# Moving the mLSTM convolution outputs and decay-weight tiles from the shared slab pool to the mixer-stage pool

A Trainium2 kernel in Tile, reviewed for correctness before it was run.

## The reference

~~~python
import jax
import jax.numpy as jnp
from jax import lax
import numpy as np
D_MODEL = 1024
BATCH = 1
SEQ = 256
DEPTH = 1
DEC_BATCH = 1
DEC_SEQ = 256
PAST_LEN = 128
N_HEADS_GLA = 4
DV_GLA = D_MODEL // N_HEADS_GLA
DK_GLA = DV_GLA // 2
GLA_LOWRANK = 16
GLA_TAU = 16.0
N_HEADS_ML = 4
DV_ML = D_MODEL // N_HEADS_ML
DK_ML = DV_ML // 2
CONV_W = 3
D_FF = 2816
CHUNK = 64
EPS = 1e-6
GLA_QK = N_HEADS_GLA * DK_GLA
GLA_V = N_HEADS_GLA * DV_GLA
ML_QK = N_HEADS_ML * DK_ML
ML_V = N_HEADS_ML * DV_ML
IN_SIZES = (GLA_QK, GLA_QK, GLA_V, GLA_V, 2 * GLA_LOWRANK, 2 * ML_QK, ML_V, ML_V, 4 * N_HEADS_ML, D_MODEL, D_MODEL)
IN_OFFSETS = tuple(int(o) for o in np.cumsum(IN_SIZES)[:-1])
D_IN = int(sum(IN_SIZES))
kernel_name = "hybrid_gla_mlstm_macaron_encoder"
def rmsnorm(x, g):
    xf = x.astype(jnp.float32)
    y = xf * lax.rsqrt(jnp.mean(xf * xf, axis=-1, keepdims=True) + EPS)
    return (y * g.astype(jnp.float32)).astype(x.dtype)
def head_rmsnorm(o, g):
    B, L, H, Dv = o.shape
    y = o * lax.rsqrt(jnp.mean(o * o, axis=-1, keepdims=True) + EPS)
    return y.reshape(B, L, H * Dv) * g.astype(jnp.float32)
def swiglu(h, w_in, w_out):
    a, g = jnp.split(h @ w_in, [D_FF], axis=-1)
    return (jax.nn.silu(a) * g) @ w_out
def to_chunks(t):
    B, L, H = t.shape[:3]
    t = t.reshape((B, L // CHUNK, CHUNK, H) + t.shape[3:])
    return jnp.moveaxis(t, (1, 3), (0, 2))
def from_chunks(t):
    t = jnp.moveaxis(t, (0, 2), (1, 3))
    B, nc, C, H = t.shape[:4]
    return t.reshape((B, nc * C, H) + t.shape[4:])
def flip(t):
    return jnp.flip(t, axis=1)
def gla_scan(q, k, v, log_a):
    qc, kc, vc, gc = (to_chunks(t) for t in (q, k, v, log_a))
    b = jnp.cumsum(gc, axis=-2)
    b_last = b[..., -1, :]
    q_in = qc * jnp.exp(b)
    k_in = kc * jnp.exp(-b)
    k_st = kc * jnp.exp(b_last[..., None, :] - b)
    mask = jnp.tril(jnp.ones((CHUNK, CHUNK), dtype=bool))
    def step(S, xs):
        qi, ki, ks, vi, bl = xs
        att = jnp.where(mask, jnp.einsum('bhtd,bhsd->bhts', qi, ki), 0.0)
        o = jnp.einsum('bhts,bhsv->bhtv', att, vi) + jnp.einsum('bhtd,bhdv->bhtv', qi, S)
        S = S * jnp.exp(bl)[..., None] + jnp.einsum('bhsd,bhsv->bhdv', ks, vi)
        return S, o
    B, _, H, DK = q.shape
    S0 = jnp.zeros((B, H, DK, v.shape[-1]), jnp.float32)
    _, o = lax.scan(step, S0, (q_in, k_in, k_st, vc, b_last))
    return from_chunks(o)
def gla_mixer(q, k, v, r, lr, w2_f, b2_f, w2_b, b2_b, g_norm):
    B, L, _ = q.shape
    f32 = jnp.float32
    qh = q.astype(f32).reshape(B, L, N_HEADS_GLA, DK_GLA) * (DK_GLA ** -0.5)
    kh = k.astype(f32).reshape(B, L, N_HEADS_GLA, DK_GLA)
    vh = v.astype(f32).reshape(B, L, N_HEADS_GLA, DV_GLA)
    lr_f, lr_b = jnp.split(lr, [GLA_LOWRANK], axis=-1)
    la_f = jax.nn.log_sigmoid((lr_f @ w2_f + b2_f).astype(f32)).reshape(B, L, N_HEADS_GLA, DK_GLA) / GLA_TAU
    la_b = jax.nn.log_sigmoid((lr_b @ w2_b + b2_b).astype(f32)).reshape(B, L, N_HEADS_GLA, DK_GLA) / GLA_TAU
    o = gla_scan(qh, kh, vh, la_f) + flip(gla_scan(flip(qh), flip(kh), flip(vh), flip(la_b)))
    return head_rmsnorm(o, g_norm) * jax.nn.silu(r.astype(f32))
def mlstm_scan(q, k, v, ig, lf):
    qc, kc, vc, ic, fc = (to_chunks(t) for t in (q, k, v, ig, lf))
    b = jnp.cumsum(fc, axis=-1)
    mask = jnp.tril(jnp.ones((CHUNK, CHUNK), dtype=bool))
    def step(carry, xs):
        Cm, n, m = carry
        qi, ki, vi, ii, bi = xs
        logD = jnp.where(mask, bi[..., :, None] - bi[..., None, :] + ii[..., None, :], -jnp.inf)
        m_inter = bi + m[..., None]
        m_t = jnp.maximum(m_inter, jnp.max(logD, axis=-1))
        Dm = jnp.exp(logD - m_t[..., None])
        w_inter = jnp.exp(m_inter - m_t)
        s = jnp.einsum('bhtd,bhsd->bhts', qi, ki) * Dm
        num = jnp.einsum('bhts,bhsv->bhtv', s, vi) + w_inter[..., None] * jnp.einsum('bhtd,bhdv->bhtv', qi, Cm)
        den = jnp.sum(s, axis=-1) + w_inter * jnp.einsum('bhtd,bhd->bht', qi, n)
        h = num / jnp.maximum(jnp.abs(den), jnp.exp(-m_t))[..., None]
        b_L = bi[..., -1]
        log_w_st = b_L[..., None] - bi + ii
        m_new = jnp.maximum(b_L + m, jnp.max(log_w_st, axis=-1))
        w_st = jnp.exp(log_w_st - m_new[..., None])
        decay = jnp.exp(b_L + m - m_new)
        Cm = decay[..., None, None] * Cm + jnp.einsum('bhs,bhsd,bhsv->bhdv', w_st, ki, vi)
        n = decay[..., None] * n + jnp.einsum('bhs,bhsd->bhd', w_st, ki)
        return (Cm, n, m_new), h
    B, _, H, DK = q.shape
    init = (jnp.zeros((B, H, DK, v.shape[-1]), jnp.float32),
            jnp.zeros((B, H, DK), jnp.float32),
            jnp.full((B, H), -jnp.inf, jnp.float32))
    _, h = lax.scan(step, init, (qc, kc, vc, ic, b))
    return from_chunks(h)
def mlstm_mixer(qk, v, o, if_pre, conv_w, conv_b, b_if, g_norm):
    B, L, _ = qk.shape
    f32 = jnp.float32
    pad = CONV_W // 2
    qkp = jnp.pad(qk, ((0, 0), (pad, pad), (0, 0)))
    conv = conv_b
    for j in range(CONV_W):
        conv = conv + qkp[:, j:j + L] * conv_w[j]
    qk_c = jax.nn.silu(conv.astype(f32))
    q, k = jnp.split(qk_c, [ML_QK], axis=-1)
    qh = q.reshape(B, L, N_HEADS_ML, DK_ML) * (DK_ML ** -0.5)
    kh = k.reshape(B, L, N_HEADS_ML, DK_ML)
    vh = v.astype(f32).reshape(B, L, N_HEADS_ML, DV_ML)
    gates = (if_pre + b_if).astype(f32).reshape(B, L, 4, N_HEADS_ML)
    ig_f, lf_f = gates[:, :, 0], jax.nn.log_sigmoid(gates[:, :, 1])
    ig_b, lf_b = gates[:, :, 2], jax.nn.log_sigmoid(gates[:, :, 3])
    h = mlstm_scan(qh, kh, vh, ig_f, lf_f) + flip(mlstm_scan(flip(qh), flip(kh), flip(vh), flip(ig_b), flip(lf_b)))
    return head_rmsnorm(h, g_norm) * jax.nn.sigmoid(o.astype(f32))
def encoder_layer(x, g_ffn1, w_ffn1_in, w_ffn1_out, g_mix, w_in, gla_w2_fwd, gla_b2_fwd, gla_w2_bwd, gla_b2_bwd,
                  gla_norm, ml_conv_w, ml_conv_b, ml_b_if, ml_norm, w_out, g_ffn2, w_ffn2_in, w_ffn2_out):
    f32 = jnp.float32
    x = x + 0.5 * swiglu(rmsnorm(x, g_ffn1), w_ffn1_in, w_ffn1_out)
    h = rmsnorm(x, g_mix)
    (gla_q, gla_k, gla_v, gla_r, gla_lr, ml_qk, ml_v, ml_o, ml_if, gate_a, gate_b) = jnp.split(h @ w_in, IN_OFFSETS, axis=-1)
    o_a = gla_mixer(gla_q, gla_k, gla_v, gla_r, gla_lr, gla_w2_fwd, gla_b2_fwd, gla_w2_bwd, gla_b2_bwd, gla_norm)
    o_b = mlstm_mixer(ml_qk, ml_v, ml_o, ml_if, ml_conv_w, ml_conv_b, ml_b_if, ml_norm)
    merged = jax.nn.sigmoid(gate_a.astype(f32)) * o_a + jax.nn.sigmoid(gate_b.astype(f32)) * o_b
    x = x + merged.astype(x.dtype) @ w_out
    x = x + 0.5 * swiglu(rmsnorm(x, g_ffn2), w_ffn2_in, w_ffn2_out)
    return x
def setup_inputs(seed: int = 0) -> dict:
    key = jax.random.key(seed)
    ks = jax.random.split(key, 24)
    f32 = jnp.float32
    def nrm(k, shape, scale):
        return jax.random.normal(k, shape, f32) * scale
    def gain(k, shape):
        return 1.0 + 0.02 * jax.random.normal(k, shape, f32)
    forget_bias = jnp.concatenate([jnp.zeros((N_HEADS_ML,), f32), jnp.linspace(3.0, 6.0, N_HEADS_ML, dtype=f32)])
    if_base = jnp.tile(forget_bias, 2)
    return {
        "x_prompt": jax.random.normal(ks[0], (BATCH, SEQ, D_MODEL), f32),
        "x_sample": jax.random.normal(ks[1], (DEC_BATCH, DEC_SEQ, D_MODEL), f32),
        "g_ffn1": gain(ks[2], (DEPTH, D_MODEL)),
        "w_ffn1_in": nrm(ks[3], (DEPTH, D_MODEL, 2 * D_FF), D_MODEL ** -0.5),
        "w_ffn1_out": nrm(ks[4], (DEPTH, D_FF, D_MODEL), D_FF ** -0.5),
        "g_mix": gain(ks[5], (DEPTH, D_MODEL)),
        "w_in": nrm(ks[6], (DEPTH, D_MODEL, D_IN), D_MODEL ** -0.5),
        "gla_w2_fwd": nrm(ks[7], (DEPTH, GLA_LOWRANK, GLA_QK), GLA_LOWRANK ** -0.5),
        "gla_b2_fwd": nrm(ks[8], (DEPTH, GLA_QK), 0.1),
        "gla_w2_bwd": nrm(ks[9], (DEPTH, GLA_LOWRANK, GLA_QK), GLA_LOWRANK ** -0.5),
        "gla_b2_bwd": nrm(ks[10], (DEPTH, GLA_QK), 0.1),
        "gla_norm": gain(ks[11], (DEPTH, GLA_V)),
        "ml_conv_w": nrm(ks[12], (DEPTH, CONV_W, 2 * ML_QK), CONV_W ** -0.5),
        "ml_conv_b": nrm(ks[13], (DEPTH, 2 * ML_QK), 0.02),
        "ml_b_if": if_base + nrm(ks[14], (DEPTH, 4 * N_HEADS_ML), 0.1),
        "ml_norm": gain(ks[15], (DEPTH, ML_V)),
        "w_out": nrm(ks[16], (DEPTH, D_MODEL, D_MODEL), D_MODEL ** -0.5),
        "g_ffn2": gain(ks[17], (DEPTH, D_MODEL)),
        "w_ffn2_in": nrm(ks[18], (DEPTH, D_MODEL, 2 * D_FF), D_MODEL ** -0.5),
        "w_ffn2_out": nrm(ks[19], (DEPTH, D_FF, D_MODEL), D_FF ** -0.5),
        "g_final": gain(ks[20], (D_MODEL,)),
    }
def reference(x_prompt, x_sample, g_ffn1, w_ffn1_in, w_ffn1_out, g_mix, w_in, gla_w2_fwd, gla_b2_fwd,
              gla_w2_bwd, gla_b2_bwd, gla_norm, ml_conv_w, ml_conv_b, ml_b_if, ml_norm, w_out, g_ffn2,
              w_ffn2_in, w_ffn2_out, g_final):
    def trunk(x):
        for l in range(DEPTH):
            x = encoder_layer(x, g_ffn1[l], w_ffn1_in[l], w_ffn1_out[l], g_mix[l], w_in[l],
                              gla_w2_fwd[l], gla_b2_fwd[l], gla_w2_bwd[l], gla_b2_bwd[l], gla_norm[l],
                              ml_conv_w[l], ml_conv_b[l], ml_b_if[l], ml_norm[l], w_out[l],
                              g_ffn2[l], w_ffn2_in[l], w_ffn2_out[l])
        return rmsnorm(x, g_final)
    y_prompt = trunk(x_prompt)
    y_sample = trunk(x_sample)
    return (y_prompt, y_sample)
_drawn_inputs = setup_inputs
def setup_inputs(seed=0):
    import zlib
    import numpy as np
    out = dict(_drawn_inputs(seed))
    spreads = {}
    factors = {'g_ffn1': 5.495,
     'g_mix': 3.398,
     'gla_b2_fwd': 6.998,
     'gla_w2_bwd': 2.803,
     'gla_b2_bwd': 6.272,
     'gla_norm': 81.543,
     'ml_conv_b': 64.0,
     'ml_norm': 200.0,
     'g_ffn2': 36.57,
     'g_final': 25.829}
    for name, (base, spread) in spreads.items():
        noise = np.random.default_rng([zlib.crc32(name.encode()), seed]).standard_normal(out[name].shape)
        drawn = base * np.exp(spread * noise) if base else spread * noise
        out[name] = jnp.asarray(drawn.astype(out[name].dtype))
    for name, factor in factors.items():
        out[name] = (out[name] * factor).astype(out[name].dtype)
    return out
~~~

## The kernel before

This version deadlocked:

~~~text
DeadlockException: Deadlock detected!
Tile drh13_5812 (needed by I-5814, InstTensorCopy from kernel.py::609) is waiting for a slot of tag 'slab' of pool 'sp' (bufs=44); all of that tag's slots are held by drh03_5793, drh12_5764, drl03_5794, drl12_5765, dxh2_5722, dxh3_5770, dxl2_5723, dxl3_5771, o000_4193, o001_4786, o010_4197, o011_4790, o020_4214, o021_4807, o030_4218, o031_4811, o100_5274, o110_5295, o120_5316, o130_5337, vh_vm1_0_5698, vh_vm1_1_5704, vh_vm1_2_5710, vh_vm1_3_5716, vl_vm1_0_5699, vl_vm1_1_5705, vl_vm1_2_5711, vl_vm1_3_5717, xh_m0_3374, xh_m1_3408, xh_m2_3444, xh_m3_3480, xh_m4_3516, xh_m5_3552, xh_m6_3588, xh_m7 [cut]
Tile pm1200_5861 (needed by I-5862, InstMatmult from kernel.py::404) is waiting for a slot of tag 'sc' of pool 'pc' (bufs=4); all of that tag's slots are held by pm0200_5819, pm0201_5824, pm0210_5840, pm0211_5848.
Tile pt_gb00_0_6145 (needed by I-6155, InstMatmult from kernel.py::382) is waiting for a slot of tag 'acc' of pool 'pa' (bufs=4); all of that tag's slots are held by pt_ga00_0_5993, pt_ga00_1_5994, pt_ga00_2_5995, pt_ga00_3_5996.
Tile whi_gb00_3_6241 (needed by I-6243, InstTensorCopy from kernel.py::71) is waiting for a slot of tag 'whi' of pool 'wp_4' (bufs=3); all of that tag's slots are held by whi_gb00_0_6151, whi_gb00_1_6181, whi_gb00_2_6211.
[cut]
~~~

Parts that the change does not touch are left out, as marked.

~~~python
from contextlib import ExitStack, contextmanager
import numpy as np
import concourse.bass as bass
import concourse.tile as tile
from concourse import mybir
from concourse._compat import with_exitstack
F32 = mybir.dt.float32
F32R = mybir.dt.float32r
I32 = mybir.dt.int32
AF = mybir.ActivationFunctionType
ALU = mybir.AluOpType
P = 128
D = 1024
KD = D // P
T = 512
SEQ = 256
DFF = 2816
KF = DFF // P
NH = 4
EPS = 1e-6
TAU_INV = 1.0 / 16.0
DK_SCALE = 128.0 ** -0.5
NEG = -1.0e30
C_G1, C_GM, C_G2, C_GF = 0, 8, 16, 24
C_CW, C_CB, C_B2, C_BG, C_MF, C_MB, C_ID = 32, 56, 64, 72, 73, 74, 75
C_ROW = C_ID + P
N_PAR = C_ROW + 24
@with_exitstack
def encoder_kernel(ctx: ExitStack, tc: tile.TileContext, xT, par, w2, gnorm, mask,
                   w_f1, w_o1, w_small, w_mix, w_tm, w_out, w_f2, w_o2, out):
    nc = tc.nc
    cp = ctx.enter_context(tc.tile_pool(name="cp", bufs=1))
    sp = ctx.enter_context(tc.tile_pool(name="sp", bufs=44))
    tp = ctx.enter_context(tc.tile_pool(name="tp", bufs=7))
    rp = ctx.enter_context(tc.tile_pool(name="rp", bufs=1))
    pa = ctx.enter_context(tc.tile_pool(name="pa", bufs=4, space=bass.MemoryType.PSUM))
    pc = ctx.enter_context(tc.tile_pool(name="pc", bufs=4, space=bass.MemoryType.PSUM))
    dp = ctx.enter_context(tc.tile_pool(name="dp", bufs=1, space=bass.MemoryType.DRAM))
    stage = {}
    @contextmanager
    def pools(**sizes):
        with ExitStack() as es:
            for n, b in sizes.items():
                stage[n] = es.enter_context(tc.tile_pool(name=f"{n}_{len(opened)}", bufs=b, reuse_waits="tile"))
# ... lines 45 to 49 left out
    def slab(name, dt=F32, shape=(P, T)):
        return sp.tile(list(shape), dt, tag="slab", name=name)
    def mslab(name, dt=F32, shape=(P, T)):
        return stage["ms"].tile(list(shape), dt, tag="mslab", name=name)
    def tmp(name, shape=(P, T)):
        return tp.tile(list(shape), F32, tag="tmp", name=name)
    def mtmp(name, shape=(P, T)):
        return stage["mt"].tile(list(shape), F32, tag="mtmp", name=name)
    def small(name, w):
        return cp.tile([P, w], F32, tag=f"small{w}", name=name, bufs=6)
    def acc(name, wide=False):
        return scp(name) if wide else pa.tile([P, T], F32, tag="acc", name=name)
    def scp(name, shape=(P, T)):
        return pc.tile(list(shape), F32, tag="sc", name=name)
    def load_w(src, name, width=8 * P):
        raw = stage["wp"].tile([P, 8 * P], F32, tag="raw", name=f"raw_{name}")
        nc.sync.dma_start(raw[:, :width], src)
        return raw
    def split_w(raw, name, width=8 * P):
        hi = stage["wp"].tile([P, 8 * P], F32R, tag="whi", name=f"whi_{name}")
        lo = stage["wp"].tile([P, 8 * P], F32R, tag="wlo", name=f"wlo_{name}")
# ... lines 71 to 74 left out
    ones = cp.tile([P, P], F32, name="ones")
    nc.gpsimd.memset(ones, 1.0)
    pt = cp.tile([P, N_PAR], F32, name="pt")
    x = [cp.tile([P, T], F32, name=f"x{k}") for k in range(KD)]
# ... lines 79 to 81 left out
    def w_raw(name):
        return stage["raw"].tile([P, 3, T], F32, tag="raw", name=f"raw_{name}")
    def w_sum(name):
        return stage["sum"].tile([P, 3, T], F32, tag="sum", name=f"sum_{name}")
    def w_pair(n, w, name):
        return [stage[n].tile([P, w, T], F32R, tag=f"{n}{p}", name=f"{n}{p}_{name}") for p in "hl"]
    NF = 6
# ... lines 89 to 99 left out
    eps = cp.tile([P, 1], F32, name="eps")
    nc.gpsimd.memset(eps, EPS)
    unit = cp.tile([P, 4, 2], F32, name="unit")
    nc.gpsimd.memset(unit, 0.0)
    nc.gpsimd.memset(unit[:, 0:2, 0:1], 1.0)
    zrow = cp.tile([8, P], F32, name="zrow")
# ... lines 106 to 135 left out
    def rms_stat(sq, name):
        with tc.high_priority():
            rc = rms_cols([sq], range(4), name)
            ps = spread(rc, name)
            r = rp.tile([P, T], F32, tag="r", name=f"r_{name}")
            nc.scalar.copy(r, ps)
        return r, rc
    def split_x(k, gcol, sq, name):
        hi = slab(f"xh_{name}{k}", F32R)
        lo = slab(f"xl_{name}{k}", F32R)
        nc.scalar.activation(hi, x[k], AF.Copy, scale=col(gcol + k))
        nc.vector.scalar_tensor_tensor(out=lo, in0=x[k], scalar=col(gcol + k), in1=hi.bitcast(F32),
# ... lines 148 to 196 left out
    def x_sums(gcol, r, name):
        res = [[] for _ in range(7)]
        b11 = None
        for k in range(4):
# ... lines 201 to 204 left out
            L, R = slice(0, SEQ), slice(SEQ, T)
# ... lines 206 to 210 left out
            if k % 2 == 0:
                b11 = [slab(f"xc{p}_{name}{k}", F32R) for p in "hl"]
            split2(*(p[:, L if k % 2 == 0 else R] for p in b11), u[:, L])
            res[0].append([p[:, L if k % 2 == 0 else R] for p in b11])
            for n, src in enumerate((v, t, w)):
                hl = [slab(f"xc{p}_{name}{k}{n}", F32R) for p in "hl"]
                split2(*hl, src)
                res[1 + 2 * n].append([p[:, L] for p in hl])
                res[2 + 2 * n].append([p[:, R] for p in hl])
        return res
    X11, X21, X22, XT1, XT2, XT3, XT4 = range(7)
# ... lines 222 to 246 left out
    def activate(t, g, name):
        nc.vector.tensor_tensor(out=t, in0=g, in1=t, op=ALU.mult)
        h = slab(f"{name}hh", F32R), slab(f"{name}hl", F32R)
        split2(*h, t)
        return h
    def ffn(w_a, w_o, xs_of, raws, gcol, sq, name, done, last=None):
# ... lines 253 to 263 left out
        L, R = slice(0, SEQ), slice(SEQ, T)
# ... lines 265 to 325 left out
    sq1 = rp.tile([P, T], F32, tag="sq", name="sq1")
# ... lines 327 to 330 left out
    def sq_of(n):
        if n not in sqs:
            sqs[n] = rp.tile([P, T], F32, tag="sq", name=f"sq{n}")
# ... lines 334 to 338 left out
    mixer_stage.enter_context(pools(wp=3, ms=16, mt=6))
    w2s = [mslab(f"w2s{d}", F32, (64, T)) for d in range(2)]
    masks = mslab("masks", I32, (P, 4, P))
    cm, am = masks[:, 0:2, :], masks.bitcast(F32)[:, 2:4, :]
    zz = [mslab(f"zz{i}", F32, (P, 4, P)) for i in range(2)]
    for z in zz:
        nc.gpsimd.memset(z, 0.0)
# ... lines 346 to 349 left out
    rcol = cp.tile([P, 4], F32, name="rcol")
    nc.vector.tensor_copy(rcol, rc_m)
    log_exp = tc.keep_in_program_order(nc.scalar.preload_act_table_set("natural_log_exp_and_others")).ins
    ps = gemm(w_small, xsm, "small")
    ss = slab("ss")
    nc.vector.tensor_tensor(out=ss, in0=ps, in1=rm, op=ALU.mult)
    lr, lrh = slab("lr", F32R, (64, T)), slab("lrh", F32R, (64, T))
    nc.scalar.copy(lr[0:32, :], ss[0:32, :])
    nc.scalar.copy(lrh[32:64, :], ss[32:64, :])
    nc.vector.tensor_tensor(out=lr[32:64, :], in0=ss[32:64, :], in1=lrh.bitcast(F32)[32:64, :], op=ALU.subtract)
    w2h = [slab(f"w2h{d}", F32R, (64, T)) for d in range(2)]
    w2l = [slab(f"w2l{d}", F32R, (32, T)) for d in range(2)]
    for d in range(2):
        nc.scalar.copy(w2h[d], w2s[d])
# ... lines 364 to 375 left out
            for t in range(4):
                ts = slice(t * P, (t + 1) * P)
                for i in range(2):
                    k = 2 * kp + i
                    ws = slice(i * T, (i + 1) * T)
                    xh, xl = xsm[k][0][:, ts], xsm[k][1][:, ts]
                    nc.tensor.matmul(pss[t], lhsT=xh, rhs=hi[:, ws], start=k == 0, stop=False)
                    nc.tensor.matmul(pss[t], lhsT=xh, rhs=lo[:, ws], start=False, stop=False)
                    nc.tensor.matmul(pss[t], lhsT=xl, rhs=hi[:, ws], start=False, stop=k == KD - 1)
        for t in range(4):
            evac(t, pss[t])
    def values(n, name, aug):
        res = []
        w = SEQ + 2 if aug else SEQ
        def evac(t, ps):
            hi, lo = (slab(f"v{p}_{name}_{t}", F32R, (P, 2, w)) for p in "hl")
            ps = ps.rearrange("p (h f) -> p h f", h=2)
            nc.scalar.activation(hi[:, :, :SEQ], ps, AF.Copy, scale=rcol[:, t:t + 1])
            nc.vector.scalar_tensor_tensor(out=lo[:, :, :SEQ], in0=ps, scalar=rcol[:, t:t + 1],
                                           in1=hi.bitcast(F32)[:, :, :SEQ], op0=ALU.mult, op1=ALU.subtract)
            if aug:
                nc.gpsimd.tensor_copy(hi[:, :, SEQ:], unit[:, 0:2, :])
                nc.gpsimd.tensor_copy(lo[:, :, SEQ:], unit[:, 2:4, :])
            res.append((hi, lo))
        gemm_t(n, name, evac)
        return res
    def pv(ps, blocks):
        for n, ((ph, pl), (vh, vl)) in enumerate(blocks):
            nc.tensor.matmul(ps, lhsT=ph, rhs=vh, start=n == 0, stop=False)
            nc.tensor.matmul(ps, lhsT=ph, rhs=vl, start=False, stop=False)
            nc.tensor.matmul(ps, lhsT=pl, rhs=vh, start=False, stop=n == len(blocks) - 1)
    G = [[[None] * 2 for _ in range(4)] for _ in range(2)]
    ssq = [cp.tile([P, 4, NH], F32, name=f"ssq{mx}") for mx in range(2)]
    def head_sq(mx, h, t, o):
        nc.scalar.activation(tmp(f"oj_{mx}{h}{t}", (P, SEQ)), o, AF.Square, accum_out=ssq[mx][:, t, h:h + 1])
    def head_rms(mx):
        r = cp.tile([P, 4 * NH], F32, name=f"hr{mx}")
        rsqrt(r, ssq[mx].rearrange("p t h -> p (t h)"), 1.0 / SEQ, f"hr{mx}")
        return r
    o_all = {}
    def o_slot(mx, h, t):
        if (mx, t, h // 2) not in o_all:
            o_all[mx, t, h // 2] = slab(f"o{mx}{t}{h // 2}", shape=(P, 2, SEQ))
        return o_all[mx, t, h // 2][:, h % 2, :]
    def gla_prep(h, qh, kh):
        E = []
        for d in range(2):
            zp = scp(f"z{d}{h}")
            f = slice(h * P, (h + 1) * P)
            nc.tensor.matmul(zp, lhsT=w2h[d][:, f], rhs=lr[0:64, :], start=True, stop=False)
            nc.tensor.matmul(zp, lhsT=w2l[d][:, f], rhs=lr[0:32, :], start=False, stop=True)
            m_, l_ = mtmp(f"zm{d}{h}"), mtmp(f"zl{d}{h}")
            neg_softplus(m_, l_, zp, col(C_B2 + 4 * d + h))
            b = mtmp(f"zb{d}{h}")
            for c in range(4):
                s = slice(c * P, (c + 1) * P)
                o_, i0, i1 = b[:, s], m_[:, s], l_[:, s]
                if d:
                    o_, i0, i1 = o_[:, ::-1], i0[:, ::-1], i1[:, ::-1]
                nc.vector.tensor_tensor_scan(out=o_, data0=i0, data1=i1, initial=0.0,
                                             op0=ALU.add, op1=ALU.subtract)
            b4 = b.rearrange("p (c t) -> p c t", t=P)
            qc, kc = (1, 0) if d == 0 else (0, 1)
            edge = (P - 1) if d == 0 else 0
            ex = mslab(f"ex{d}{h}", F32, (P, 2, 2, P))
            eq = mslab(f"eq{d}{h}", F32, (P, 4, P))
            ek = mslab(f"ek{d}{h}", F32, (P, 4, P))
            q4 = qh.rearrange("p (c t) -> p c t", t=P)
            k4 = kh.rearrange("p (c t) -> p c t", t=P)
            nc.scalar.activation(ex[:, 0], b4[:, qc::2, :], AF.Exp, scale=TAU_INV)
            nc.vector.tensor_tensor(out=ex[:, 1], in0=b4[:, kc::2, :],
                                    in1=b4[:, kc::2, edge:edge + 1].broadcast_to([P, 2, P]), op=ALU.subtract)
            nc.scalar.activation(ex[:, 1], ex[:, 1], AF.Exp, scale=-TAU_INV)
            nc.vector.tensor_tensor(out=ek, in0=b4, in1=b4[:, :, 63 + d:64 + d].broadcast_to([P, 4, P]),
                                    op=ALU.subtract)
            nc.scalar.activation(eq, ek, AF.Exp, scale=TAU_INV)
            nc.scalar.activation(ek, ek, AF.Exp, scale=-TAU_INV)
            nc.vector.tensor_tensor(out=eq, in0=eq, in1=q4, op=ALU.mult)
            nc.vector.tensor_tensor(out=ek, in0=ek, in1=k4, op=ALU.mult)
            nc.vector.tensor_tensor(out=ex[:, 0], in0=ex[:, 0], in1=q4[:, qc::2, :], op=ALU.mult)
            nc.vector.tensor_tensor(out=ex[:, 1], in0=ex[:, 1], in1=k4[:, kc::2, :], op=ALU.mult)
            E.append((eq, ek, ex))
        return E
    def gla_weights(h, E):
        res = []
        for q in range(2):
            A = scp(f"gA{q}{h}", (P, 4, P))
            for n, (d, c) in enumerate(((1, 0), (0, 1), (0, 0), (1, 1))):
                eq, ek, _ = E[d]
                nc.tensor.matmul(A[:, n, :], lhsT=ek[:, 2 * q + c, :], rhs=eq[:, 2 * q + c, :], start=True, stop=True)
            B = scp(f"gB{q}{h}", (P, 2, P))
            for d in range(2):
                ex = E[d][2]
                nc.tensor.matmul(B[:, d, :], lhsT=ex[:, 1, q, :], rhs=ex[:, 0, q, :], start=True, stop=True)
            z = zz[q]
            nc.vector.copy_predicated(z[:, 0:2, :], cm, A[:, 0:2, :])
            nc.vector.copy_predicated(z[:, 2:4, :], cm[:, ::-1, :], A[:, 2:4, :])
            dg = tmp(f"gd{q}{h}", (P, 2, P))
            nc.vector.tensor_tensor(out=dg, in0=z[:, 0:2, :], in1=z[:, 2:4, :], op=ALU.add)
            hi, lo = (slab(f"gp{p}{q}{h}", F32R, (P, 4, P)) for p in "hl")
            for sl, src in ((slice(1, 3), B), (slice(0, 4, 3), dg)):
                nc.scalar.copy(hi[:, sl, :], src)
                nc.vector.tensor_tensor(out=lo[:, sl, :], in0=src, in1=hi.bitcast(F32)[:, sl, :], op=ALU.subtract)
            res.append((hi, lo))
        return res
    def gla_values(h, v):
        for q in range(2):
            hi, lo = pp_g[h][q]
            ops = scp(f"ops_g{q}{h}", (P, 2, SEQ))
            for c in range(2):
                pv(ops[:, c, :], [((hi[:, 2 * s + c, :], lo[:, 2 * s + c, :]), [p[:, h % 2, :] for p in v[2 * q + s]])
                                  for s in range(2)])
            for c in range(2):
                nc.scalar.copy(o_slot(0, h, 2 * q + c), ops[:, c, :])
                head_sq(0, h, 2 * q + c, ops[:, c, :])
    def gla_half(n):
        E = {}
        for h in (2 * n, 2 * n + 1):
            qh, kh = slab(f"gq{h}"), slab(f"gk{h}")
            nc.vector.scalar_tensor_tensor(out=qh, in0=gemm(w_mix[h], xsm, f"gq{h}"), scalar=DK_SCALE, in1=rm,
                                           op0=ALU.mult, op1=ALU.mult)
            nc.vector.tensor_tensor(out=kh, in0=gemm(w_mix[4 + h], xsm, f"gk{h}"), in1=rm, op=ALU.mult)
            E[h] = gla_prep(h, qh, kh)
        v = values(n, f"vg{n}", False)
        pp_g.extend(gla_weights(h, E[h]) for h in (2 * n, 2 * n + 1))
        for h in (2 * n, 2 * n + 1):
            gla_values(h, v)
    pp_g = []
    gla_half(0)
    def grow(name, w=T):
        return slab(name, shape=(8, w)) if w == T else cp.tile([8, w], F32, name=name)
    gI, gM, gL, gF, gF2, gN = (grow(n) for n in ("gI", "gM", "gL", "gF", "gF2", "gN"))
    gR = slab("gR")
    nc.gpsimd.memset(gR, 0.0)
    gC, gX, gE = gR[0:8, :], gR[32:40, :], gR[64:72, :]
    gN2 = grow("gN2")
    nc.vector.tensor_scalar(out=gI, in0=ss[64:72, :], scalar1=pt[64:72, C_BG:C_BG + 1], scalar2=None, op0=ALU.add)
    neg_softplus(gM, gL, ss[96:104, :], pt[96:104, C_BG:C_BG + 1])
    for c in range(4):
        s = slice(c * P, (c + 1) * P)
        nc.vector.tensor_tensor_scan(out=gF[:, s], data0=gM[:, s], data1=gL[:, s], initial=0.0,
                                     op0=ALU.add, op1=ALU.subtract)
        nc.vector.tensor_tensor_scan(out=gF2[:, s][:, ::-1], data0=gM[:, s][:, ::-1], data1=gL[:, s][:, ::-1],
                                     initial=0.0, op0=ALU.add, op1=ALU.subtract)
    mf, mb = pt[0:8, C_MF:C_MF + 1], pt[0:8, C_MB:C_MB + 1]
    def merge_dir(a, b):
        nc.vector.tensor_scalar(out=b, in0=b, scalar1=mb, scalar2=None, op0=ALU.mult)
        nc.vector.scalar_tensor_tensor(out=a, in0=a, scalar=mf, in1=b, op0=ALU.mult, op1=ALU.add)
    gT = grow("gT", 4)
    gT2 = grow("gT2", 4)
    nc.vector.tensor_copy(gT, gF[:, P - 1::P])
    nc.vector.tensor_copy(gT2, gF2[:, ::P])
    merge_dir(gF, gF2)
    nc.vector.tensor_tensor(out=gC, in0=gI, in1=gF, op=ALU.subtract)
    gSt = grow("gSt", 4)
    for q in range(2):
        for (c, tot) in ((2 * q, gT), (2 * q + 1, gT2)):
            s = slice(c * P, (c + 1) * P)
            nc.vector.tensor_scalar(out=gX[:, s], in0=gC[:, s], scalar1=tot[:, c:c + 1], scalar2=None, op0=ALU.add)
        a, b = slice(2 * q * P, (2 * q + 1) * P), slice((2 * q + 1) * P, (2 * q + 2) * P)
        nc.vector.tensor_tensor_scan(out=gN[:, a], data0=zrow, data1=gC[:, a], initial=-3.0e38,
                                     op0=ALU.add, op1=ALU.max)
        nc.vector.tensor_tensor(out=gSt[:, 2 * q:2 * q + 1], in0=gN[:, a][:, P - 1:P], in1=gT[:, 2 * q:2 * q + 1],
                                op=ALU.add)
        nc.vector.tensor_tensor_scan(out=gN[:, b], data0=zrow, data1=gC[:, b], initial=gSt[:, 2 * q:2 * q + 1],
                                     op0=ALU.add, op1=ALU.max)
        nc.vector.tensor_tensor_scan(out=gN2[:, b][:, ::-1], data0=zrow, data1=gC[:, b][:, ::-1], initial=-3.0e38,
                                     op0=ALU.add, op1=ALU.max)
        nc.vector.tensor_tensor(out=gSt[:, 2 * q + 1:2 * q + 2], in0=gN2[:, b][:, 0:1],
                                in1=gT2[:, 2 * q + 1:2 * q + 2], op=ALU.add)
        nc.vector.tensor_tensor_scan(out=gN2[:, a][:, ::-1], data0=zrow, data1=gC[:, a][:, ::-1],
                                     initial=gSt[:, 2 * q + 1:2 * q + 2], op0=ALU.add, op1=ALU.max)
    merge_dir(gN, gN2)
    nc.vector.tensor_tensor(out=gN2, in0=gF, in1=gN, op=ALU.add)
    nc.vector.tensor_scalar(out=gN2, in0=gN2, scalar1=-88.0, scalar2=None, op0=ALU.max)
    nc.scalar.activation(gE, gN2, AF.Exp, scale=-1.0)
    nc.vector.tensor_scalar(out=gN, in0=gN, scalar1=-1.0, scalar2=None, op0=ALU.mult)
    cc_ps = scp("cc_ps", (P, 4, 24))
    for t in range(4):
        nc.tensor.matmul(cc_ps[:, t, :], lhsT=gR[:, t * P:(t + 1) * P], rhs=pt[:, C_ROW:C_ROW + 24],
                         start=True, stop=True)
    cc = cp.tile([P, 3, 4, 8], F32, name="cc")
    nc.vector.tensor_copy(cc.rearrange("p i t r -> p t i r"), cc_ps.rearrange("p t (i r) -> p t i r", i=3))
    d_nm = dp.tile([8, T], F32, name="d_nm")
    nc.gpsimd.dma_start(d_nm, gN)
    gla_half(1)
    head_r = [head_rms(0), None]
    def conv(ps, c, name):
        a = tmp(f"ca{name}")
        nc.vector.tensor_tensor(out=a, in0=ps, in1=rm, op=ALU.mult)
        o = slab(f"cv{name}")
        w = lambda j: col(C_CW + 3 * c + j)
        nc.vector.tensor_scalar(out=o, in0=a, scalar1=w(1), scalar2=col(C_CB + c), op0=ALU.mult, op1=ALU.add)
        a3, o3 = (t.rearrange("p (s t) -> p s t", s=2) for t in (a, o))
        nc.vector.scalar_tensor_tensor(out=o3[:, :, 1:], in0=a3[:, :, :SEQ - 1], scalar=w(0), in1=o3[:, :, 1:],
                                       op0=ALU.mult, op1=ALU.add)
        nc.vector.scalar_tensor_tensor(out=o3[:, :, :SEQ - 1], in0=a3[:, :, 1:], scalar=w(2),
                                       in1=o3[:, :, :SEQ - 1], op0=ALU.mult, op1=ALU.add)
        nc.scalar.activation(o, o, AF.Silu)
        return o
    def mlstm_weights(h, qh, kh):
        nmb, nmm, res = [], [], []
        dxs = [slab(f"dx{p}{h}", F32R, (P, 2, 2, P)) for p in "hl"]
        for d in range(2):
            t = mtmp(f"nmb{d}{h}", (P, 4, P))
            nc.gpsimd.dma_start(t.rearrange("p c t -> p (c t)"), d_nm[4 * d + h:4 * d + h + 1, :].broadcast_to([P, T]))
            u = mtmp(f"nmm{d}{h}", (P, 4, P))
            nc.gpsimd.tensor_tensor(out=u, in0=t, in1=am[:, d:d + 1, :].broadcast_to([P, 4, P]), op=ALU.add)
            nmb.append(t)
            nmm.append(u)
        for q in range(2):
            S = scp(f"mS{q}{h}", (P, 4, P))
            for c in range(2):
                s0 = q * SEQ + c * P
                nc.tensor.matmul(S[:, 2 * c:2 * c + 2, :], lhsT=kh[:, s0:s0 + P],
                                 rhs=qh[:, q * SEQ:(q + 1) * SEQ], start=True, stop=True)
            c0, c1 = 2 * q, 2 * q + 1
            fr, br = h, 4 + h
            dr, dx = tmp(f"dr{q}{h}", (P, 4, P)), tmp(f"dx{q}{h}", (P, 2, P))
            for dst, src, bias in (
                (dr[:, 0, :], nmm[1][:, c0, :], cc[:, 0, c0, br:br + 1]),
                (dr[:, 1, :], nmb[0][:, c1, :], cc[:, 1, c0, fr:fr + 1]),
                (dr[:, 2, :], nmb[1][:, c0, :], cc[:, 1, c1, br:br + 1]),
                (dr[:, 3, :], nmm[0][:, c1, :], cc[:, 0, c1, fr:fr + 1]),
                (dx[:, 0, :], nmm[0][:, c0, :], cc[:, 0, c0, fr:fr + 1]),
                (dx[:, 1, :], nmm[1][:, c1, :], cc[:, 0, c1, br:br + 1]),
            ):
                nc.scalar.activation(dst, src, AF.Exp, bias=bias)
            nc.vector.scalar_tensor_tensor(out=dr, in0=S, scalar=DK_SCALE, in1=dr, op0=ALU.mult, op1=ALU.mult)
            nc.vector.scalar_tensor_tensor(out=dx, in0=S[:, 0::3, :], scalar=DK_SCALE, in1=dx,
                                           op0=ALU.mult, op1=ALU.mult)
            drs = [slab(f"dr{p}{q}{h}", F32R, (P, 4, P)) for p in "hl"]
            for src, (hi, lo) in ((dr, drs), (dx, [p[:, q] for p in dxs])):
                nc.scalar.copy(hi, src)
                nc.vector.tensor_tensor(out=lo, in0=src, in1=hi.bitcast(F32), op=ALU.subtract)
            res.append((drs, [p[:, q] for p in dxs]))
        return res
    def mlstm_values(h, v):
        for q in range(2):
            dr, dx = pp_m[h][q]
            r = lambda n, s: ([p[:, n, :] for p in dr], [p[:, h % 2, :] for p in v[2 * q + s]])
            e = lambda n: ([p[:, n, :] for p in dx], [p[:, h % 2, :] for p in v[2 * q + n]])
            for c in range(2):
                fwd = [e(0)] if c == 0 else [r(1, 0), r(3, 1)]
                bwd = [r(0, 0), r(2, 1)] if c == 0 else [e(1)]
                nd = small(f"nd{q}{h}{c}", 2)
                nm = []
                for d, parts in enumerate((fwd, bwd)):
                    ps = scp(f"pm{q}{h}{c}{d}", (P, SEQ + 2))
                    pv(ps, parts)
                    nc.scalar.activation(nd[:, d:d + 1], ps[:, SEQ:SEQ + 1], AF.Abs)
                    nm.append(ps)
                nc.vector.tensor_tensor(out=nd, in0=nd, in1=cc[:, 2, 2 * q + c, h::4], op=ALU.max)
                nc.vector.reciprocal(out=nd, in_=nd)
                o = o_slot(1, h, 2 * q + c)
                nc.scalar.activation(o, nm[0][:, :SEQ], AF.Copy, scale=nd[:, 0:1])
                nc.vector.scalar_tensor_tensor(out=o, in0=nm[1][:, :SEQ], scalar=nd[:, 1:2], in1=o,
                                               op0=ALU.mult, op1=ALU.add)
                head_sq(1, h, 2 * q + c, o)
    pp_m = []
    for n in range(2):
        qk = []
        for h in (2 * n, 2 * n + 1):
            qh = conv(gemm(w_mix[8 + h], xsm, f"mq{h}"), h, f"mq{h}")
            kh = conv(gemm(w_mix[12 + h], xsm, f"mk{h}"), 4 + h, f"mk{h}")
            qk.append((h, qh, kh))
        v = values(2 + n, f"vm{n}", True)
        pp_m += [mlstm_weights(*a) for a in qk]
        for h in (2 * n, 2 * n + 1):
            mlstm_values(h, v)
    head_r[1] = head_rms(1)
    def gates(mx, n):
        gn = slab(f"gn{mx}{n}")
        nc.scalar.dma_start(gn, gnorm[mx, n:n + 1, :].broadcast_to([P, T]))
        def first(t, ps):
            e = slab(f"ge{mx}{n}{t}")
            g = G[mx][t][n] = slab(f"G{mx}{n}{t}")
            nc.scalar.activation(e, ps, AF.Sigmoid, scale=rcol[:, t:t + 1])
            if mx == 0:
                nc.vector.scalar_tensor_tensor(out=g, in0=ps, scalar=rcol[:, t:t + 1], in1=e,
                                               op0=ALU.mult, op1=ALU.mult)
                nc.vector.tensor_tensor(out=g, in0=g, in1=gn, op=ALU.mult)
            else:
                nc.vector.tensor_tensor(out=g, in0=e, in1=gn, op=ALU.mult)
            for i in range(2):
                f = slice(i * SEQ, (i + 1) * SEQ)
                c = 4 * t + 2 * n + i
                nc.vector.scalar_tensor_tensor(out=g[:, f], in0=o_slot(mx, 2 * n + i, t), scalar=head_r[mx][:, c:c + 1],
                                               in1=g[:, f], op0=ALU.mult, op1=ALU.mult)
        def second(t, ps):
            e = slab(f"gf{mx}{n}{t}")
            g = G[mx][t][n]
            nc.scalar.activation(e, ps, AF.Sigmoid, scale=rcol[:, t:t + 1])
            nc.vector.tensor_tensor(out=g, in0=g, in1=e, op=ALU.mult)
            if mx == 1:
                nc.vector.tensor_tensor(out=G[0][t][n], in0=G[0][t][n], in1=g, op=ALU.add)
        gemm_t(4 + 4 * mx + 2 * n, f"ga{mx}{n}", first)
        gemm_t(5 + 4 * mx + 2 * n, f"gb{mx}{n}", second)
    for n in range(2):
        gates(0, n)
        gates(1, n)
    ms = []
    for f in range(KD):
        ps = scp(f"tr{f}")
        for t in range(4):
            nc.tensor.transpose(out=ps[:, t * P:(t + 1) * P], in_=G[0][t][f // 4][:, (f % 4) * P:(f % 4 + 1) * P],
                                identity=ident)
        hi, lo = slab(f"mh{f}", F32R), slab(f"ml{f}", F32R)
        nc.scalar.copy(hi, ps)
        nc.vector.tensor_tensor(out=lo, in0=ps, in1=hi.bitcast(F32), op=ALU.subtract)
        ms.append((hi, lo))
    xs2 = []
    for i in range(KD):
        ps = gemm(w_out[i], ms, f"wo{i}", i % 2 == 1)
        nc.vector.tensor_tensor(out=x[i], in0=ps, in1=x[i], op=ALU.add)
        xs2.append(split_x(i, C_G2, sq_of("b"), "b"))
    mixer_stage.close()
    last_stage = ExitStack()
    last_stage.enter_context(pools(**ffn_pools))
    raw2 = []
    for kp in range(4):
        t = (w_raw, w_sum)[kp % 2](f"second{kp}").rearrange("p a b -> p (a b)")
        t = t.rearrange("p (i m f) -> p i m f", i=2, m=NF)
        for i in range(2):
            k = 2 * kp + i
            nc.sync.dma_start(t[:, i], w_f2[0:NF, :, k * P:(k + 1) * P].rearrange("m p f -> p m f"))
        raw2.append(t)
    xg = {}
    out3 = out.rearrange("(n k p) t -> n p k t", k=2, p=P)
    def done2(i):
        sqf = sq_of("f")
        add_sq(i, sqf, "f")
        for half in range(2):
            if i % 2 == 0:
                xg[half, i // 2] = slab(f"xg{half}{i // 2}", shape=(P, 2, SEQ))
            nc.scalar.activation(xg[half, i // 2][:, i % 2, :], x[i][:, half * SEQ:(half + 1) * SEQ], AF.Copy,
                                 scale=col(C_GF + i))
    def last2(hi, lo, hs):
        i = KD - 1
        sql = tmp("sql")
        n = len(hs)
        for half in range(2):
            cs = slice(half * SEQ, (half + 1) * SEQ)
            ps = acc(f"ps_f2l{half}")[:, :SEQ]
            for k in range(n):
                f = slice(k * P, (k + 1) * P)
                mm3(ps, hi[:, f], lo[:, f], hs[k][0][:, cs], hs[k][1][:, cs], k == 0, k == n - 1)
            nc.vector.scalar_tensor_tensor(out=x[i][:, cs], in0=ps, scalar=0.5, in1=x[i][:, cs],
                                           op0=ALU.mult, op1=ALU.add)
            nc.vector.tensor_tensor(out=sql[:, cs], in0=x[i][:, cs], in1=x[i][:, cs], op=ALU.mult)
            rf = spread(rms_cols([sq_of("f"), sql], (2 * half, 2 * half + 1), f"f{half}"), f"f{half}").unsqueeze(1)
            for n_ in range(KD // 2):
                y = tmp(f"y{n_}{half}", (P, 2, SEQ))
                xs = xg[half, n_]
                if n_ < KD // 2 - 1:
                    nc.vector.tensor_tensor(out=y, in0=xs, in1=rf.broadcast_to([P, 2, SEQ]), op=ALU.mult)
                else:
                    nc.vector.tensor_tensor(out=y[:, 0:1, :], in0=xs[:, 0:1, :], in1=rf, op=ALU.mult)
                    nc.vector.scalar_tensor_tensor(out=y[:, 1:2, :], in0=x[i][:, cs].unsqueeze(1),
                                                   scalar=col(C_GF + i), in1=rf, op0=ALU.mult, op1=ALU.mult)
                (nc.sync if n_ % 2 else nc.scalar).dma_start(out3[n_, :, :, cs], y)
    ffn(w_f2, w_o2, lambda k: xs2[k], raw2, C_G2, sq_of("b"), "f2", done2, last2)
    last_stage.close()
def _stationary(w, n):
    k = w.shape[0] // P
    return w.reshape(k, P, n, P).transpose(2, 1, 0, 3).reshape(n, P, k * P)
def _cols(v, n):
    return v.reshape(n, P).T
def _layout(i):
    f32 = np.float32
    a = {}
    x = np.concatenate([np.asarray(i["x_prompt"])[0], np.asarray(i["x_sample"])[0]], axis=0)
    a["xT"] = x.T
    par = np.zeros((P, N_PAR), f32)
    for c, n in ((C_G1, "g_ffn1"), (C_GM, "g_mix"), (C_G2, "g_ffn2")):
        par[:, c:c + 8] = _cols(np.asarray(i[n])[0], 8)
    par[:, C_GF:C_GF + 8] = _cols(np.asarray(i["g_final"]), 8)
    cw = np.asarray(i["ml_conv_w"])[0]
    for j in range(3):
        par[:, C_CW + j:C_CW + 24:3] = _cols(cw[j], 8)
    par[:, C_CB:C_CB + 8] = _cols(np.asarray(i["ml_conv_b"])[0], 8)
    par[:, C_B2:C_B2 + 4] = _cols(np.asarray(i["gla_b2_fwd"])[0], 4)
    par[:, C_B2 + 4:C_B2 + 8] = _cols(np.asarray(i["gla_b2_bwd"])[0], 4)
    bif = np.asarray(i["ml_b_if"])[0]
    par[64:68, C_BG], par[68:72, C_BG] = bif[0:4], bif[8:12]
    par[96:100, C_BG], par[100:104, C_BG] = bif[4:8], bif[12:16]
    par[0:4, C_MF], par[4:8, C_MB] = 1.0, 1.0
    par[:, C_ID:C_ID + P] = np.eye(P, dtype=f32)
    for r in range(3):
        par[32 * r:32 * r + 8, C_ROW + 8 * r:C_ROW + 8 * r + 8] = np.eye(8, dtype=f32)
    a["par"] = par
    w2 = np.zeros((64, 2 * T), f32)
    for r in (0, 32):
        w2[r:r + 16, 0:T] = np.asarray(i["gla_w2_fwd"])[0]
        w2[r + 16:r + 32, T:] = np.asarray(i["gla_w2_bwd"])[0]
    a["w2"] = w2
    a["gnorm"] = np.stack([np.asarray(i[n])[0].reshape(2, T) for n in ("gla_norm", "ml_norm")])
    s, t = np.arange(P)[:, None], np.arange(P)[None, :]
    mfw, mbw = s <= t, s >= t
    am = np.where(np.stack([mfw, mbw], axis=1), 0.0, NEG).astype(f32)
    a["mask"] = np.concatenate([np.stack([mbw, mfw], axis=1).astype(np.int32), am.view(np.int32)], axis=1)
    wi = np.asarray(i["w_in"])[0]
    o = np.cumsum([0, 512, 512, 1024, 1024, 32, 1024, 1024, 1024, 16, 1024, 1024])
    sec = [wi[:, o[n]:o[n + 1]] for n in range(11)]
    gq, gk, gv, gr, glr, mqk, mv, mo, mif, ga, gb = sec
    small = np.zeros((D, P), f32)
    small[:, 0:32], small[:, 32:64] = glr, glr
    small[:, 64:68], small[:, 68:72] = mif[:, 0:4], mif[:, 8:12]
    small[:, 96:100], small[:, 100:104] = mif[:, 4:8], mif[:, 12:16]
    a["w_small"] = _stationary(small, 1)[0]
    a["w_mix"] = _stationary(np.concatenate([gq, gk, mqk], axis=1), 16)
    half = lambda m, n: m[:, n * T:(n + 1) * T].reshape(4, 2, P, T).transpose(0, 2, 1, 3).reshape(4, P, 2 * T)
    a["w_tm"] = np.stack([half(m, n) for m, n in (
        (gv, 0), (gv, 1), (mv, 0), (mv, 1), (gr, 0), (ga, 0), (gr, 1), (ga, 1), (mo, 0), (gb, 0), (mo, 1), (gb, 1))])
    for n, wn, on in (("f1", "w_ffn1_in", "w_ffn1_out"), ("f2", "w_ffn2_in", "w_ffn2_out")):
        w = np.asarray(i[wn])[0].reshape(D, 2, KF, P).transpose(0, 2, 1, 3).reshape(D, 2 * DFF)
        a["w_" + n] = _stationary(w, 2 * KF)
        a["w_o" + n[1]] = _stationary(np.asarray(i[on])[0], KD)
    a["w_out"] = _stationary(np.asarray(i["w_out"])[0], KD)
    return {n: np.ascontiguousarray(v) for n, v in a.items()}
_ARGS = ["xT", "par", "w2", "gnorm", "mask", "w_f1", "w_o1", "w_small", "w_mix", "w_tm", "w_out", "w_f2", "w_o2"]
def kernel(**inputs):
# ... lines 798 to 802 left out
    for name in _ARGS:
        v = laid[name]
        arrays[f"in_{name}"] = v
        args.append(nc.dram_tensor(f"in_{name}", v.shape, mybir.dt.from_np(v.dtype), kind="ExternalInput").ap())
    out = nc.dram_tensor("out_yT", (D, T), F32, kind="ExternalOutput").ap()
# ... lines 808 to 813 left out
~~~

## The change

The change relieves the 44-slot `slab` tag in the mLSTM half of the mixer, where the previous build stopped for lack of slots. The convolved q and k tiles, the pairs `dxs` and the weight pairs `drs` are taken from the 16-slot `mslab` tag instead. That tag is nearly idle once the GLA decay tiles are dead. Shapes, dtypes and arithmetic stay as they were, and no pool changes size.

~~~diff
--- before.py
+++ after.py
@@ -562,9 +562,9 @@
     head_r = [head_rms(0), None]
     def conv(ps, c, name):
         a = tmp(f"ca{name}")
         nc.vector.tensor_tensor(out=a, in0=ps, in1=rm, op=ALU.mult)
-        o = slab(f"cv{name}")
+        o = mslab(f"cv{name}")
         w = lambda j: col(C_CW + 3 * c + j)
         nc.vector.tensor_scalar(out=o, in0=a, scalar1=w(1), scalar2=col(C_CB + c), op0=ALU.mult, op1=ALU.add)
         a3, o3 = (t.rearrange("p (s t) -> p s t", s=2) for t in (a, o))
         nc.vector.scalar_tensor_tensor(out=o3[:, :, 1:], in0=a3[:, :, :SEQ - 1], scalar=w(0), in1=o3[:, :, 1:],
@@ -574,9 +574,9 @@
         nc.scalar.activation(o, o, AF.Silu)
         return o
     def mlstm_weights(h, qh, kh):
         nmb, nmm, res = [], [], []
-        dxs = [slab(f"dx{p}{h}", F32R, (P, 2, 2, P)) for p in "hl"]
+        dxs = [mslab(f"dx{p}{h}", F32R, (P, 2, 2, P)) for p in "hl"]
         for d in range(2):
             t = mtmp(f"nmb{d}{h}", (P, 4, P))
             nc.gpsimd.dma_start(t.rearrange("p c t -> p (c t)"), d_nm[4 * d + h:4 * d + h + 1, :].broadcast_to([P, T]))
             u = mtmp(f"nmm{d}{h}", (P, 4, P))
@@ -603,9 +603,9 @@
                 nc.scalar.activation(dst, src, AF.Exp, bias=bias)
             nc.vector.scalar_tensor_tensor(out=dr, in0=S, scalar=DK_SCALE, in1=dr, op0=ALU.mult, op1=ALU.mult)
             nc.vector.scalar_tensor_tensor(out=dx, in0=S[:, 0::3, :], scalar=DK_SCALE, in1=dx,
                                            op0=ALU.mult, op1=ALU.mult)
-            drs = [slab(f"dr{p}{q}{h}", F32R, (P, 4, P)) for p in "hl"]
+            drs = [mslab(f"dr{p}{q}{h}", F32R, (P, 4, P)) for p in "hl"]
             for src, (hi, lo) in ((dr, drs), (dx, [p[:, q] for p in dxs])):
                 nc.scalar.copy(hi, src)
                 nc.vector.tensor_tensor(out=lo, in0=src, in1=hi.bitcast(F32), op=ALU.subtract)
             res.append((drs, [p[:, q] for p in dxs]))
~~~

## The check

The check is the build for the chip, then a run in the instruction-level simulator with its race detector on. The run must end, and the outputs must be finite and agree with the reference within bounds. The ways it can end:

A. it passes
B. a data race: two accesses to the same memory (SBUF, PSUM or DRAM) that nothing orders, a PSUM bank conflict among them
C. a semaphore race: a wait that different increments can meet, or an increment or clear that is not ordered with a wait and can change what the wait sees
D. deadlock or hang: instructions wait on each other for ever, whether the build finds the cycle, the simulator stops, or the run times out
E. NaN or inf turns up in an output or on the way
F. wrong values: finite, but they differ from the reference by more than the check allows
G. a read of memory that was never written or still holds another tile's data, or an access out of bounds
H. the build refuses the kernel: no space, an operand or instruction that the hardware rules do not allow, or a check of the builder such as low-precision accumulation
I. the chip stops the program with an error

## The review, before the run

**Rule used.** First writes within one tag follow code order. A slot shortage can therefore close a cycle only where the tiles live in program order exceed the tag's `bufs`, and run-ahead did not free enough. Each tag is counted on that basis.

**The old deadlock.** The 44 holders were 16 `xh_m`/`xl_m`, 8 `o0..`, 4 `o1.0`, 8 `vh_/vl_vm1` and 8 `dr`/`dx`. `drh13` waited for a slot. `o101` stood behind it in the tag, so `mlstm_values(2)` could not drain the four `pm02..` banks and `pm1200` could not start.

**`slab` after the change.**
- mLSTM n=0: 16 x + 8 o0 + 8 v + 4 o1 = 36.
- mLSTM n=1: 16 + 8 + 4 + 8 + 4 = 40. If `vm0` still overlaps `vm1` before the second o1 group, the count is 44, and the `vm0` readers need no further slab.
- Gates: 16 x + 16 o + `gn` + `ge` + one `G` = 35. Each `G` then replaces a freed `o`, since `o_slot(mx, 2 * n + i, t)` is last read there.
- Transposes: 8 `G` + 16 `mh`/`ml` = 24. In the `w_out` loop, 16 `ms` + 16 `xs2` = 32.

**`mslab` (16 slots), the tag that now takes the load.**
- GLA, unchanged: `masks` 1 + `zz` 2 + two heads of `ex`/`eq`/`ek` for two directions, 12, gives 15. The `w2s` tiles are dead by then.
- mLSTM, one n: `masks` stays because `am` is read. There are 4 `cv`, 4 `dx` and 8 `dr`, nominally 17.
- They do not all live together. `qh` and `kh` are last read by the `mS1{h}` matmul, before `drh1{h}` is written.
- At `dxl3` the count is at most 1 + 6 + 4 + 2 = 13. At `drl13` it is at most 1 + 12 = 13.
- `drh13` cannot be written before `mS13` exists, and `sc` order puts `mS02` and `mS12` earlier, so the head-2 `cv` tiles are free by then.
- From n=0 to n=1, 12 old weights + `masks` + 4 new `cv` would be 17. The new `ca` tiles follow every `oj_1..` of n=0 in the `tmp` tag, so the old weights have been consumed by then.
- At the start of n=0, `cv` may wait for the GLA tiles. `gla_weights` needs only earlier `sc`, `tmp` and `slab` tiles, so this drains.

**Other tags.** `mtmp` needs 4 per head of 6. `tmp` needs 2 per q of 7. `sc` needs 2 `pm` at a time of 4. `acc` takes 4 per `gemm_t` and each is evacuated. None is changed.

**Lifetime.** `stage["ms"]` belongs to the pool opened by `pools(wp=3, ms=16, mt=6)`. `mixer_stage.close()` comes after `xs2`, well past the last `pv` read of `drs` or `dxs`.

**Space.** Every moved tile is 512 four-byte elements, the existing `mslab` size, and pool sizes are unchanged. The mixer total is about 207 KiB by the visible lines. That is tight, but the previous schedule had already allocated inside this stage.

**Dtypes and reads.** `F32R` goes through to `mslab`'s `tile` call, and `hi.bitcast(F32)` still applies. `scalar.copy` and the subtract fill both halves of every `drs`. `dxs[:, q]` is written for both q before `e(n)` reads it. `cv` is written in full by `tensor_scalar` before the shifted updates.

**Races.** The moved tiles are touched only by engines through tracked accesses, with no DMA. `reuse_waits="tile"` is the setting the GLA tiles in that pool already use.

**Numerics.** Unchanged. Block order in `pv`, the `dr` indices, `S[:, 0::3, :]` and the denominator column at `SEQ` are consistent.

**Least trusted.** The second FFN under `sp` = 44 was never scheduled in the previous build, and much of `ffn` is not shown. The first FFN uses the same function and emits 16 `xh_m`/`xl_m` tiles, where the second emits 8 `xg`. The first got through, so the second should need no more.

Chances: A 0.77, B 0.02, C 0.01, D 0.10, E 0.02, F 0.04, G 0.01, H 0.02, I 0.01.
Forecast: A

## The result

The version passed the check. It also gave the right result on a Trainium2 chip.

## Why

**What the earlier try shows.** The report names 44 `slab` holders: 28 legible tiles that are not `x` tiles, the eight `xh_m` tiles, and a cut remainder that the code makes the eight `xl_m`. The waiter is `drh13`, written in `mlstm_weights` for q=1, h=3. It comes before `mlstm_values(2)` in the code, where `o101` is first written through `o_slot(1, h, 2 * q + c)`.

Both tiles drew from `slab`, so `o101` stood behind `drh13`. The banks `pm0200`, `pm0201`, `pm0210` and `pm0211` were full, because the copy out of each pair needs an `o1` tile. `pm1200`, later still, waited for one of those banks. The readers of `drh12` write the `pm12..` banks, so `drh12` could not be freed and `drh13` got no slot. The `acc` and `whi` waits belong to `gates`, later in the code, whose `gn`, `ge` and `G` tiles queue in `slab` behind all of this.

**Why the cycle is gone.** `drs = [mslab(...)]` puts the waiter in another tag from `o101`. In the earlier build the `pm02..` matmuls had already been scheduled ahead of `drh13`, since `drh02` and `drl02` are no longer among the holders. The o1 tiles that their copies out need now meet a `slab` with room: 16 x, 8 o0, 4 o1 and 8 `vm1` tiles make 36, and four more o1 tiles make 40 of 44. In code order the old demand was 48 before the second o1 group, with 4 `dx` and 8 `dr` added.

**Why `mslab` does not take over the fault.** The nominal set for one n is 17 for 16 slots: `masks`, 4 `cv`, 4 `dx`, 8 `dr`. They are not live together. `qh` and `kh` are last read by the `mS` matmuls, and a `dr` tile is written only after `dr` has been multiplied by `S`. By the last `dr` the live set is at most 13, or 15 if head 3's two `cv` tiles are not yet released.

Between n=0 and n=1 the sum is again 17: 12 weights, `masks` and 4 `cv`. Here `conv` first writes `tmp(f"ca{name}")`. That tag's order places it after every `oj_1..` tile of n=0, and the last of those needs the last `pv` result. The old weights are read out by then.

**Lifetimes and values.** All moved tiles are [P, 512] four-byte elements, the existing `mslab` size. `mixer_stage.close()` stands after the last reader. Slots now repeat under `reuse_waits="tile"`, as they already did for the `ex`, `eq` and `ek` tiles, and the run with the race detector passed. No operand, index or operation changed.

**A slip that could hurt.** Moving the o1 tiles to `mslab` as well would again put `o101` behind `drh13` in one tag. Without `cv`, the nominal demand would be 1 + 4 + 4 + 8 = 17 for 16 slots, with four more o1 tiles queued behind. That is a bare count, not run: `masks` is last read before `drh03` is written, and head 2's first `dr` pair may already be free, so a deadlock is not certain.

**What is not settled.** The three moves were made together. Moving only `drs` leaves 36 + 4 + 4 = 44 in `slab` once `cv` is free, which might have sufficed; not run. The actual peak use of either tag is not printed.

## On a chip

A simulator pass need not cover every effect that depends on real timing. The chip result was right, which answers this for that run only. How often the chip run was repeated is not shown.

## The review in hindsight

The forecast was right. The step that decided it was "`o101` stood behind it in the tag, so `mlstm_values(2)` could not drain the four `pm02..` banks", followed by counting `mslab` with release points rather than stopping at the nominal 17. The handover from n=0 to n=1, closed through the `tmp` order of `ca` and `oj_1..`, was the other place where a bare count would have misled.

Two points are weaker than they read. The second FFN was closed by likeness: "The first got through, so the second should need no more" is not a count; the passing run settles it. The review also rests on live counts and does not say plainly that splitting waiter and drain across two tags breaks the cycle by itself, since head 2's values can now finish while head 3's weights wait.

## What to carry to other kernels

When a build stops for lack of slots, find the tile whose first write would let the holders drain, and check whether it queues behind the waiter in the same tag. Moving the waiter's group to another tag can cut that cycle. Then recount the receiving tag with release points, including the overlap of one loop trip with the next, because a nominal sum above `bufs` does not by itself mean a deadlock: check which dependence, or which order within another tag, lets the release come before the waiting write.
